# Full-height second query operand in the stick-breaking attention scores, with the phase-one SBUF slots rearranged to hold it

A Trainium2 kernel in Tile, reviewed for correctness before it was run.

## The reference

~~~python
import jax, jax.numpy as jnp
from jax import lax
import numpy as np
D_MODEL = 1024
BATCH = 1
SEQ = 1024
DEPTH = 2
MIX_WIDTH = D_MODEL
LRU_WIDTH = MIX_WIDTH // 2
LRU_HEADS = 8
LRU_HEAD_DIM = LRU_WIDTH // LRU_HEADS
LRU_CONV_WIDTH = 4
LRU_C = 8.0
SB_HEADS = 8
SB_HEAD_DIM = (MIX_WIDTH - LRU_WIDTH) // SB_HEADS
SB_WIDTH = SB_HEADS * SB_HEAD_DIM
Q_BLOCK = 128
IN_PROJ_WIDTH = 2 * LRU_WIDTH + 3 * SB_WIDTH
CONF_WIDTH = D_MODEL
CONF_CONV_WIDTH = 31
D_FF = 4 * D_MODEL
RMS_EPS = 1e-6
LN_EPS = 1e-5
N_EVEN = (DEPTH + 1) // 2
N_ODD = DEPTH // 2
kernel_name = "hybrid_rglru_stickbreak_conformer_trunk"
def rms_norm(x, g):
    xf = x.astype(jnp.float32)
    y = xf * lax.rsqrt(jnp.mean(xf * xf, axis=-1, keepdims=True) + RMS_EPS)
    return (y * g.astype(jnp.float32)).astype(x.dtype)
def layer_norm(x, g, b):
    xf = x.astype(jnp.float32)
    mu = jnp.mean(xf, axis=-1, keepdims=True)
    xc = xf - mu
    var = jnp.mean(xc * xc, axis=-1, keepdims=True)
    y = xc * lax.rsqrt(var + LN_EPS) * g.astype(jnp.float32) + b.astype(jnp.float32)
    return y.astype(x.dtype)
def causal_depthwise_conv(x, w, b):
    K, C = w.shape
    y = lax.conv_general_dilated(
        x, w[:, None, :].astype(x.dtype), window_strides=(1,), padding=[(K - 1, 0)],
        dimension_numbers=('NWC', 'WIO', 'NWC'), feature_group_count=C)
    return y + b
def rg_lru(x, gate_a_w, gate_a_b, gate_x_w, gate_x_b, lam):
    B, S, _ = x.shape
    xh = x.reshape(B, S, LRU_HEADS, LRU_HEAD_DIM)
    r = jax.nn.sigmoid(jnp.einsum('bshi,hij->bshj', xh, gate_a_w).reshape(B, S, LRU_WIDTH) + gate_a_b).astype(jnp.float32)
    i = jax.nn.sigmoid(jnp.einsum('bshi,hij->bshj', xh, gate_x_w).reshape(B, S, LRU_WIDTH) + gate_x_b).astype(jnp.float32)
    log_a = LRU_C * r * jax.nn.log_sigmoid(lam.astype(jnp.float32))
    a = jnp.exp(log_a)
    inp = jnp.sqrt(jnp.maximum(-jnp.expm1(2.0 * log_a), 0.0)) * (i * x.astype(jnp.float32))
    def combine(left, right):
        a_l, b_l = left
        a_r, b_r = right
        return a_l * a_r, a_r * b_l + b_r
    _, h = lax.associative_scan(combine, (a, inp), axis=1)
    return h.astype(x.dtype)
def stick_breaking_attention(q, k, v):
    B, S, H, Dh = q.shape
    scale = Dh ** -0.5
    out_blocks = []
    for blk in range(S // Q_BLOCK):
        q0 = blk * Q_BLOCK
        q1 = q0 + Q_BLOCK
        z = jnp.einsum('bthd,bshd->bhts', q[:, q0:q1].astype(jnp.float32),
                       k[:, :q1].astype(jnp.float32)) * scale
        t_pos = jnp.arange(q0, q1)[:, None]
        s_pos = jnp.arange(q1)[None, :]
        causal = s_pos < t_pos
        log_keep = jnp.where(causal, jax.nn.log_sigmoid(-z), 0.0)
        log_remain = lax.cumsum(log_keep, axis=3, reverse=True) - log_keep
        w = jnp.where(causal, jnp.exp(jax.nn.log_sigmoid(z) + log_remain), 0.0)
        out_blocks.append(jnp.einsum('bhts,bshd->bthd', w, v[:, :q1].astype(jnp.float32)))
    return jnp.concatenate(out_blocks, axis=1).astype(q.dtype)
def lru_sb_mixer(h, w_in, conv_w, conv_b, ga_w, ga_b, gx_w, gx_b, lam, w_out):
    B, S, _ = h.shape
    proj = h @ w_in
    gate, x_rec, q, k, v = jnp.split(
        proj, [LRU_WIDTH, 2 * LRU_WIDTH, 2 * LRU_WIDTH + SB_WIDTH, 2 * LRU_WIDTH + 2 * SB_WIDTH], axis=-1)
    x_rec = causal_depthwise_conv(x_rec, conv_w, conv_b)
    y_lru = jax.nn.gelu(gate) * rg_lru(x_rec, ga_w, ga_b, gx_w, gx_b, lam)
    y_sb = stick_breaking_attention(
        q.reshape(B, S, SB_HEADS, SB_HEAD_DIM),
        k.reshape(B, S, SB_HEADS, SB_HEAD_DIM),
        v.reshape(B, S, SB_HEADS, SB_HEAD_DIM)).reshape(B, S, SB_WIDTH)
    return jnp.concatenate([y_lru, y_sb], axis=-1) @ w_out
def conformer_conv_module(h, pw1_w, pw1_b, dw_w, dw_b, ln_g, ln_b, pw2_w, pw2_b):
    u = h @ pw1_w + pw1_b
    u = u[..., :CONF_WIDTH] * jax.nn.sigmoid(u[..., CONF_WIDTH:])
    u = causal_depthwise_conv(u, dw_w, dw_b)
    u = jax.nn.silu(layer_norm(u, ln_g, ln_b))
    return u @ pw2_w + pw2_b
def sq_relu_mlp(h, w1, w2):
    a = jax.nn.relu(h @ w1)
    return (a * a) @ w2
def setup_inputs(seed: int = 0) -> dict:
    key = jax.random.key(seed)
    ks = iter(jax.random.split(key, 40))
    f32 = jnp.float32
    def nrm(shape, fan_in):
        return jax.random.normal(next(ks), shape, f32) * (fan_in ** -0.5)
    def gain(shape):
        return 1.0 + 0.02 * jax.random.normal(next(ks), shape, f32)
    def bias(shape):
        return 0.02 * jax.random.normal(next(ks), shape, f32)
    x = jax.random.normal(next(ks), (BATCH, SEQ, D_MODEL), f32)
    ev_norm_g = gain((N_EVEN, D_MODEL))
    ev_w_in = nrm((N_EVEN, D_MODEL, IN_PROJ_WIDTH), D_MODEL)
    ev_conv_w = nrm((N_EVEN, LRU_CONV_WIDTH, LRU_WIDTH), LRU_CONV_WIDTH)
    ev_conv_b = bias((N_EVEN, LRU_WIDTH))
    ev_gate_a_w = nrm((N_EVEN, LRU_HEADS, LRU_HEAD_DIM, LRU_HEAD_DIM), LRU_HEAD_DIM)
    ev_gate_a_b = bias((N_EVEN, LRU_WIDTH))
    ev_gate_x_w = nrm((N_EVEN, LRU_HEADS, LRU_HEAD_DIM, LRU_HEAD_DIM), LRU_HEAD_DIM)
    ev_gate_x_b = bias((N_EVEN, LRU_WIDTH))
    u = jax.random.uniform(next(ks), (N_EVEN, LRU_WIDTH), f32, 0.9, 0.999)
    a0 = u ** (1.0 / LRU_C)
    ev_lam = jnp.log(a0) - jnp.log1p(-a0)
    ev_w_out = nrm((N_EVEN, MIX_WIDTH, D_MODEL), MIX_WIDTH)
    od_norm_g = gain((N_ODD, D_MODEL))
    od_pw1_w = nrm((N_ODD, D_MODEL, 2 * CONF_WIDTH), D_MODEL)
    od_pw1_b = bias((N_ODD, 2 * CONF_WIDTH))
    od_dw_w = nrm((N_ODD, CONF_CONV_WIDTH, CONF_WIDTH), CONF_CONV_WIDTH)
    od_dw_b = bias((N_ODD, CONF_WIDTH))
    od_ln_g = gain((N_ODD, CONF_WIDTH))
    od_ln_b = bias((N_ODD, CONF_WIDTH))
    od_pw2_w = nrm((N_ODD, CONF_WIDTH, D_MODEL), CONF_WIDTH)
    od_pw2_b = bias((N_ODD, D_MODEL))
    mlp_norm_g = gain((DEPTH, D_MODEL))
    mlp_w1 = nrm((DEPTH, D_MODEL, D_FF), D_MODEL)
    mlp_w2 = nrm((DEPTH, D_FF, D_MODEL), D_FF)
    final_g = gain((D_MODEL,))
    return {
        "x": x,
        "ev_norm_g": ev_norm_g, "ev_w_in": ev_w_in, "ev_conv_w": ev_conv_w, "ev_conv_b": ev_conv_b,
        "ev_gate_a_w": ev_gate_a_w, "ev_gate_a_b": ev_gate_a_b, "ev_gate_x_w": ev_gate_x_w,
        "ev_gate_x_b": ev_gate_x_b, "ev_lam": ev_lam, "ev_w_out": ev_w_out,
        "od_norm_g": od_norm_g, "od_pw1_w": od_pw1_w, "od_pw1_b": od_pw1_b, "od_dw_w": od_dw_w,
        "od_dw_b": od_dw_b, "od_ln_g": od_ln_g, "od_ln_b": od_ln_b, "od_pw2_w": od_pw2_w,
        "od_pw2_b": od_pw2_b,
        "mlp_norm_g": mlp_norm_g, "mlp_w1": mlp_w1, "mlp_w2": mlp_w2, "final_g": final_g,
    }
def reference(x, ev_norm_g, ev_w_in, ev_conv_w, ev_conv_b, ev_gate_a_w, ev_gate_a_b,
              ev_gate_x_w, ev_gate_x_b, ev_lam, ev_w_out,
              od_norm_g, od_pw1_w, od_pw1_b, od_dw_w, od_dw_b, od_ln_g, od_ln_b,
              od_pw2_w, od_pw2_b, mlp_norm_g, mlp_w1, mlp_w2, final_g):
    for layer in range(DEPTH):
        j = layer // 2
        if layer % 2 == 0:
            h = rms_norm(x, ev_norm_g[j])
            x = x + lru_sb_mixer(h, ev_w_in[j], ev_conv_w[j], ev_conv_b[j], ev_gate_a_w[j],
                                 ev_gate_a_b[j], ev_gate_x_w[j], ev_gate_x_b[j], ev_lam[j],
                                 ev_w_out[j])
        else:
            h = rms_norm(x, od_norm_g[j])
            x = x + conformer_conv_module(h, od_pw1_w[j], od_pw1_b[j], od_dw_w[j], od_dw_b[j],
                                          od_ln_g[j], od_ln_b[j], od_pw2_w[j], od_pw2_b[j])
        h = rms_norm(x, mlp_norm_g[layer])
        x = x + sq_relu_mlp(h, mlp_w1[layer], mlp_w2[layer])
    return rms_norm(x, final_g)
_drawn_inputs = setup_inputs
def setup_inputs(seed=0):
    import zlib
    import numpy as np
    out = dict(_drawn_inputs(seed))
    spreads = {}
    factors = {'ev_norm_g': 3.846,
     'ev_gate_a_b': 8.0,
     'ev_gate_x_b': 8.0,
     'od_norm_g': 107.708,
     'od_pw1_b': 105.272,
     'od_dw_b': 148.272,
     'od_ln_g': 200.0,
     'od_ln_b': 200.0,
     'od_pw2_b': 184.928,
     'final_g': 24.361,
     'mlp_norm_g': 8.0}
    for name, (base, spread) in spreads.items():
        noise = np.random.default_rng([zlib.crc32(name.encode()), seed]).standard_normal(out[name].shape)
        drawn = base * np.exp(spread * noise) if base else spread * noise
        out[name] = __import__('jax').numpy.asarray(drawn.astype(out[name].dtype))
    for name, factor in factors.items():
        out[name] = (out[name] * factor).astype(out[name].dtype)
    return out
~~~

## The kernel before

This version passed the check below.

~~~python
from contextlib import ExitStack, nullcontext
import concourse.bass as bass
import concourse.tile as tile
from concourse import mybir
from concourse.masks import make_identity
from concourse._compat import with_exitstack
F32 = mybir.dt.float32
F32R = mybir.dt.float32r
BF16 = mybir.dt.bfloat16
AF = mybir.ActivationFunctionType
ALU = mybir.AluOpType
PSUM = bass.MemoryType.PSUM
P = 128
D = 1024
S = 1024
C = 512
NCH = S // C
KT = D // P
NH = 2
TT = C // P
FF = 4096
KCONV = 31
HALO = KCONV - 1
G = 4
RMS_EPS = 1e-6
LN_EPS = 1e-5
@with_exitstack
def tile_hybrid_trunk(
    ctx: ExitStack,
    tc: tile.TileContext,
    x_in, ev_norm_g, ev_w_in, ev_conv_w, ev_conv_b, ev_gate_a_w, ev_gate_a_b,
    ev_gate_x_w, ev_gate_x_b, ev_lam, ev_w_out, od_norm_g, od_pw1_w, od_pw1_b,
    od_dw_w, od_dw_b, od_ln_g, od_ln_b, od_pw2_w, od_pw2_b, mlp_norm_g, mlp_w1,
    mlp_w2, final_g, out,
):
    nc = tc.nc
    V, A, T, Q = nc.vector, nc.scalar, nc.tensor, nc.gpsimd
    cp = ctx.enter_context(tc.tile_pool(name="cp", bufs=1))
    hp_ = ctx.enter_context(tc.tile_pool(name="hp", bufs=48))
    wp = ctx.enter_context(tc.tile_pool(name="wp", bufs=4))
    lp = ctx.enter_context(tc.tile_pool(name="lp", bufs=8))
    sp = ctx.enter_context(tc.tile_pool(name="sp", bufs=12))
    ps = ctx.enter_context(tc.tile_pool(name="ps", bufs=2, space=PSUM))
    def ht(name, dt=F32R):
        return hp_.tile([P, C], dt, tag="h", name=name)
    def hf(name):
        return ht(name, F32)
    def xt_(name, dt=F32):
        return ht(name, dt)
    def lt(name):
        return lp.tile([P, HALO + C], F32, tag="l", name=name)
    def mm_ps(name):
        return mmp[0].tile([P, C], F32, tag="mm", bufs=mmp[1], name=name)
    def m1_ps(name):
        return mmp[0].tile([P, C], F32, tag="m1", bufs=2, name=name)
    def tr_ps(name):
        return ps.tile([P, C], F32, tag="tr", bufs=2, name=name)
    ident = cp.tile([P, P], F32, name="ident")
    make_identity(nc, ident)
    ident_b = cp.tile([P, P], BF16, name="ident_b")
    make_identity(nc, ident_b)
    mask = cp.tile([P, P], BF16, name="mask")
    Q.memset(mask, 0.0)
    Q.affine_select(out=mask, in_=mask, pattern=[[-1, P]], compare_op=ALU.is_gt,
                    fill=-1e30, base=0, channel_multiplier=1)
    mhalf = cp.tile([P, 1], F32, name="mhalf")
    Q.memset(mhalf, -0.5)
    waiting, credit = [], [0.0]
    def paced(ins, n):
        credit[0] = credit[0] + n if waiting else 0.0
        while waiting and credit[0] >= 1:
            with tc.issue_after(ins.ins):
                waiting.pop(0)()
            credit[0] -= 1
    def raw_tile(name):
        return wp.tile([P, 2048], F32, tag="raw", bufs=2, name=name)
    def split_w(raw, name):
        hi = wp.tile([P, 1024], F32R, tag="wh", bufs=4, name=f"wh_{name}")
        lo = wp.tile([P, 1024], F32R, tag="wl", bufs=4, name=f"wl_{name}")
        A.copy(hi, raw)
        paced(V.tensor_tensor(lo, raw, hi.bitcast(F32), op=ALU.subtract), 1)
        return hi, lo
    def col_units(w, c0, c1, name):
        raw = raw_tile(f"raw_{name}")
        wk = w.rearrange("(k p) m -> p k m", p=P)
        if c1 == c0 + P:
            r3 = raw.rearrange("p (k m) -> p k m", k=KT)
            nc.sync.dma_start(r3, wk[:, :, c0:c0 + 2 * P])
            srcs = [r3[:, :, i * P:(i + 1) * P] for i in range(2)]
        else:
            r4 = raw.rearrange("p (i k m) -> p i k m", i=2, k=KT)
            srcs = [r4[:, i] for i in range(2)]
            for r, c in zip(srcs, (c0, c1)):
                nc.sync.dma_start(r, wk[:, :, c:c + P])
        def unit(i):
            hi = wp.tile([P, KT, P], F32R, tag="wh", bufs=4, name=f"wh_{name}{i}")
            lo = wp.tile([P, KT, P], F32R, tag="wl", bufs=4, name=f"wl_{name}{i}")
            A.copy(hi, srcs[i])
            paced(V.tensor_tensor(lo, srcs[i], hi.bitcast(F32), op=ALU.subtract), 2)
            return hi, lo
        return unit
    def row_load(w, k0, c0, name):
        raw = raw_tile(f"raw_{name}")
        ks = [k0 + i for i in range(4)] if isinstance(k0, int) else list(k0)
        i = 0
        while i < 4:
            n = 1
            while i + n < 4 and ks[i + n] == ks[i] + n:
                n += 1
            nc.sync.dma_start(raw[:, i * C:(i + n) * C].rearrange("p (k m) -> p k m", k=n),
                              w[ks[i] * P:(ks[i] + n) * P, c0:c0 + C].rearrange("(k p) m -> p k m", p=P))
            i += n
        return raw
    def row_unit(raw, i, name):
        hi, lo = split_w(raw[:, i * 1024:(i + 1) * 1024], f"{name}{i}")
        return [(hi[:, j * C:(j + 1) * C], lo[:, j * C:(j + 1) * C]) for j in range(2)]
    def row_units(w, k0, c0, name):
        raw = row_load(w, k0, c0, name)
        return row_unit(raw, 0, name) + row_unit(raw, 1, name)
    def mm3(acc, prs):
        n = len(prs)
        for i, ((lh, ll), (rh, rl)) in enumerate(prs):
            T.matmul(acc, ll, rh, start=(i == 0), stop=False)
            T.matmul(acc, lh, rl, start=False, stop=False)
            T.matmul(acc, lh, rh, start=False, stop=(i == n - 1))
    def colmm(acc, unit, hT):
        hi, lo = unit
        mm3(acc, [((hi[:, k, :], lo[:, k, :]), hT[k]) for k in range(KT)])
    def split(src, name):
        hi, lo = ht(f"{name}h"), ht(f"{name}l")
        A.copy(hi, src)
        V.tensor_tensor(lo, src, hi.bitcast(F32), op=ALU.subtract)
        return hi, lo
    def rstd_of(xt, junk, name, vector=False):
        rs = sp.tile([P, 1], F32, tag="rs", name=f"rs_{name}")
        if vector:
            st = sp.tile([P, NH, 6], F32, tag="st", name=f"nst_{name}")
            for h in range(NH):
                V.bn_stats(st[:, h, :], xt[h])
            mv = sp.tile([P, 2], F32, tag="mv", name=f"nmv_{name}")
            V.bn_aggr(mv, st)
            V.scalar_tensor_tensor(rs, mv[:, 0:1], mv[:, 0:1], mv[:, 1:2], op0=ALU.mult, op1=ALU.add)
            Q.tensor_scalar(rs, rs, RMS_EPS, None, op0=ALU.add)
        else:
            ss = sp.tile([P, 2], F32, tag="ss", name=f"ss_{name}")
            for h in range(NH):
                A.activation(junk, xt[h], AF.Square, accum_out=ss[:, h:h + 1])
            Q.tensor_tensor(rs, ss[:, 0:1], ss[:, 1:2], op=ALU.add)
            Q.tensor_scalar(rs, rs, 1.0 / D, RMS_EPS, op0=ALU.mult, op1=ALU.add)
        Q.tensor_tensor(rs, rs, mhalf, op=ALU.pow)
        return rs
    def norm(xt, g, g0, temp, name):
        res = []
        for _ in norm_parts(xt, g, g0, temp, name, TT, res):
            pass
        return res
    def norm_parts(xt, g, g0, temp, name, nt, res):
        rs = []
        for t0 in range(0, TT, nt):
            ts = slice(t0 * P, (t0 + nt) * P)
            for h in range(NH):
                xn = [temp(f"xn_{name}{h}{t}")[:, :C] for t in range(t0, t0 + nt)]
                for t in range(t0, t0 + nt):
                    if h == 0:
                        rs.append(rstd_of(xt[t], xn[t - t0], f"{name}{t}", name == "e0" and t % 2 == 1))
                    V.tensor_scalar(xn[t - t0], xt[t][h], rs[t], None, op0=ALU.mult)
                for kk in range(KT // NH):
                    k = h * (KT // NH) + kk
                    pt = tr_ps(f"nps_{name}{k}")[:, :nt * P]
                    for i in range(nt):
                        T.transpose(pt[:, i * P:(i + 1) * P], xn[i][:, kk * P:(kk + 1) * P], ident)
                    if t0 == 0:
                        res.append((ht(f"hh_{name}{k}"), ht(f"hl_{name}{k}")))
                    hi, lo = res[k]
                    gk = vec(g, g0 + k)
                    ins = A.activation(hi[:, ts], pt, AF.Identity, scale=gk)
                    ins2 = V.scalar_tensor_tensor(lo[:, ts], pt, gk, hi[:, ts].bitcast(F32), op0=ALU.mult,
                                                  op1=ALU.subtract)
                    yield ins, ins2
    def load_x(c, temp, name, ts=range(TT)):
        xt = []
        for t in ts:
            r = (c * TT + t) * P
            hs = [temp(f"{name}{c}{t}{h}") for h in range(NH)]
            for h in range(NH):
                nc.sync.dma_start(hs[h], x_in[0, r:r + P, h * C:(h + 1) * C])
            xt.append(hs)
        return xt
    def rows_into_x(acts, ws, h, xt, name):
        for t in range(TT):
            acc = mm_ps(f"o_{name}{t}")
            mm3(acc, [((a[0][:, t * P:(t + 1) * P], a[1][:, t * P:(t + 1) * P]), w)
                      for a, w in zip(acts, ws)])
            paced(V.tensor_tensor(xt[t][h], acc, xt[t][h], op=ALU.add), 1.5)
    def mlp(layer, hT, xt, name):
        acts, units = {}, {}
        def m1(f):
            if f % 2 == 0:
                units[f] = units[f + 1] = col_units(mlp_w1[layer], f * P, (f + 1) * P, f"w1{name}{f}")
            acc = m1_ps(f"m1_{name}{f}")
            colmm(acc, units[f](f % 2), hT)
            r = bt(f"r_{name}{f}")
            A.activation(r, acc, AF.Relu)
            hi, lo = bt(f"ah_{name}{f}", F32R), bt(f"al_{name}{f}", F32R)
            A.activation(hi, r, AF.Square)
            A.activation(r, r, AF.Square)
            paced(V.tensor_tensor(lo, r, hi.bitcast(F32), op=ALU.subtract), 2.5)
            acts[f] = (hi, lo)
        def m2(g, h):
            ws = row_units(mlp_w2[layer], g * G, h * C, f"w2{name}{g}{h}")
            rows_into_x([acts[g * G + i] for i in range(G)], ws, h, xt, f"{name}{g}{h}")
        NF = FF // P
        order = [(m1, f) for f in range(G)]
        for g in range(NG):
            n = (g + 1) * G
            order += [(m1, n)] if n < NF else []
            order += [(m2, g, 0), (m2, g, 1)]
            order += [(m1, f) for f in range(n + 1, min(n + G, NF))]
        return [(i, lambda s=s: s[0](*s[1:])) for i, s in enumerate(order)]
    NG = FF // (G * P)
    w_in = ev_w_in[0]
    y = [[None] * KT for _ in range(NCH)]
    dp = ctx.enter_context(tc.tile_pool(name="dp", bufs=1, space=bass.MemoryType.DRAM))
    with tc.tile_pool(name="p1", bufs=1) as p1, tc.tile_pool(name="ps1", bufs=1, space=PSUM) as ps1:
        mmp = (ps1, 2)
        def qt(name):
            return p1.tile([P, C], F32R, tag="q", bufs=7, name=name)
        def rt(name):
            return p1.tile([P, C], F32, tag="r", bufs=3, name=name)
        def at(name):
            return p1.tile([P, C + 8], F32, tag="a", bufs=6, name=name)
        def yt(name):
            return p1.tile([P, C], F32, tag="y", bufs=2, name=name)
        vecs = {}
        def load_vecs(groups, dma, name):
            rows = [(nm, ap.rearrange("a (k p) -> (a k) p", p=P)) for nm, ap in groups]
            nrow = sum(r.shape[0] for _, r in rows)
            t = cp.tile([P, nrow], F32, name=f"vec{name}")
            raw, off = lt(f"vraw{name}"), 0
            for nm, ap in rows:
                n = ap.shape[0]
                dma(raw[off:off + n, :P], ap)
                vecs[nm] = (t, off)
                off += n
            pt = tr_ps(f"vecps{name}")
            T.transpose(pt[:, :nrow], raw[:nrow, :P], ident[:nrow, :nrow])
            V.tensor_copy(t, pt[:, :nrow])
        def vec(nm, i):
            t, off = vecs[nm]
            return t[:, off + i:off + i + 1]
        NB = 2
        xa = load_x(0, xt_, "xa", range(NB))
        load_vecs([("ev_g", ev_norm_g)], nc.scalar.dma_start, "e")
        wraw = [row_load(w_in, 0, 2048, "v0")]
        xa += load_x(0, xt_, "xa", range(NB, TT))
        wraw.append(row_load(w_in, 4, 2048, "v1"))
        xa2 = load_x(1, xt_, "xa")
        vt, wv, hT = [], [], [[]]
        def v_cols(c, ts=range(TT)):
            for t in ts:
                acc = mm_ps(f"v{c}{t}")
                mm3(acc, [((hT[c][k][0][:, t * P:(t + 1) * P], hT[c][k][1][:, t * P:(t + 1) * P]), wv[k])
                          for k in range(KT)])
                v_ = xt_(f"vt{c}{t}")
                A.copy(v_, acc)
                vt.append(v_)
        for i, (ins, ins2) in enumerate(norm_parts(xa, "ev_g", 0, at, "e0", NB, hT[0])):
            if i < KT and i % 2 == 0:
                with ExitStack() as st:
                    if i >= KT // 2:
                        st.enter_context(tc.issue_after(ins.ins))
                        st.enter_context(tc.issue_after(ins2.ins))
                    wv.extend(row_unit(wraw[i // 4], i // 2 % 2, f"v{i // 4}"))
            if i % KT == KT - 1:
                v_cols(0, range(i // KT * NB, (i // KT + 1) * NB))
        hT.append(norm(xa2, "ev_g", 0, at, "e1"))
        v_cols(1)
        load_vecs([("conv_b", ev_conv_b), ("ga_b", ev_gate_a_b), ("gx_b", ev_gate_x_b), ("lam", ev_lam),
                   ("conv_w", ev_conv_w[0]), ("od_g", od_norm_g), ("mlp_g", mlp_norm_g),
                   ("pw1_b", od_pw1_b), ("dw_b", od_dw_b), ("ln_g", od_ln_g), ("ln_b", od_ln_b)],
                  nc.sync.dma_start, "r")
        dwT = cp.tile([P, KCONV * KT], F32, name="dwT")
        nr = KCONV * KT // 2
        dw_rows = od_dw_w[0].rearrange("t (k p) -> (t k) p", p=P)
        for h in range(2):
            draw = lt(f"draw{h}")
            nc.sync.dma_start(draw[:nr, :P], dw_rows[h * nr:(h + 1) * nr])
            pt = tr_ps("dwps")
            T.transpose(pt[:, :nr], draw[:nr, :P], ident[:nr, :nr])
            V.tensor_copy(dwT[:, h * nr:(h + 1) * nr], pt[:, :nr])
        lam = vecs["lam"][0][:, vecs["lam"][1]:vecs["lam"][1] + 4]
        lc = [cp.tile([P, 4], F32, name=f"lc{i}") for i in range(6)]
        V.tensor_scalar(lc[0], lam, -1.0, None, op0=ALU.mult)
        V.tensor_tensor(lc[0], lc[0], lam, op=ALU.min)
        V.memset(lc[1], 2.718281828459045)
        Q.tensor_tensor(lc[1], lc[1], lc[0], op=ALU.pow)
        V.tensor_scalar(lc[2], lc[1], 2.0, None, op0=ALU.add)
        V.reciprocal(lc[3], lc[2])
        V.tensor_tensor(lc[2], lc[1], lc[3], op=ALU.mult)
        V.tensor_tensor(lc[3], lc[2], lc[2], op=ALU.mult)
        V.tensor_scalar(lc[4], lc[3], 1.0 / 17.0, None, op0=ALU.mult)
        for d in (15.0, 13.0, 11.0, 9.0, 7.0, 5.0, 3.0):
            V.scalar_tensor_tensor(lc[4], lc[4], 1.0 / d, lc[3], op0=ALU.add, op1=ALU.mult)
        V.scalar_tensor_tensor(lc[4], lc[4], 1.0, lc[2], op0=ALU.add, op1=ALU.mult)
        V.tensor_scalar(lc[5], lam, 0.0, 4.0, op0=ALU.min, op1=ALU.mult)
        c4 = cp.tile([P, 4], F32, name="c4")
        V.scalar_tensor_tensor(c4, lc[4], -8.0, lc[5], op0=ALU.mult, op1=ALU.add)
        gaw, gxw = [p1.tile([P, 4, P], F32, name=n) for n in ("gaw", "gxw")]
        for gw, src in ((gaw, ev_gate_a_w), (gxw, ev_gate_x_w)):
            Q.memset(gw, 0.0)
            s4 = src[0].rearrange("(c h) i j -> h i c j", h=2)
            for h in range(2):
                nc.sync.dma_start(gw[h * 64:(h + 1) * 64, :, h * 64:(h + 1) * 64], s4[h])
        last = [None] * 4
        LAST = (3, 7)
        SETS = ((0, 1, 2, 4), (3, 5, 6, 7))
        def keep(c, k, t):
            y[c][k] = t
            if k not in LAST:
                y[c][k] = dp.tile([P, C], F32, name=f"yd{c}{k}")
                nc.sync.dma_start(y[c][k], t)
        def lru(m, xr, gt):
            xc = [lt(f"xc{m}{c}")[:, :C] for c in range(NCH)]
            nt, ig = [None] * NCH, [None] * NCH
            def decay(c):
                A.activation(xc[c], xr[c][:, 3:3 + C], AF.Identity, bias=vec("conv_b", m),
                             scale=vec("conv_w", 12 + m))
                for k in range(3):
                    V.scalar_tensor_tensor(xc[c], xr[c][:, k:k + C], vec("conv_w", 4 * k + m), xc[c],
                                           op0=ALU.mult, op1=ALU.add)
                pr = tr_ps(f"pr{m}{c}")
                T.matmul(pr, gaw[:, m, :], xc[c], start=True, stop=True)
                nt[c] = rt(f"nt{m}{c}")
                A.activation(nt[c], pr, AF.Sigmoid, bias=vec("ga_b", m))
                A.activation(nt[c], nt[c], AF.Tanh, scale=c4[:, m:m + 1])
                return A.activation(nt[c], nt[c], AF.Relu, scale=-1.0)
            def gate(c):
                pi = tr_ps(f"pi{m}{c}")
                T.matmul(pi, gxw[:, m, :], xc[c], start=True, stop=True)
                ig[c] = rt(f"ig{m}{c}")
                A.activation(ig[c], pi, AF.Sigmoid, bias=vec("gx_b", m))
                V.tensor_tensor(ig[c], ig[c], xc[c], op=ALU.mult)
            def gelu(c):
                gl = xc[c]
                A.activation(gl, gt[c], AF.Square, scale=0.044715 ** 0.5)
                V.scalar_tensor_tensor(gl, gl, 1.0, gt[c], op0=ALU.add, op1=ALU.mult)
                A.activation(gl, gl, AF.Tanh, scale=0.7978845608028654)
                V.scalar_tensor_tensor(gt[c], gl, 1.0, gt[c], op0=ALU.add, op1=ALU.mult)
            def scan(c):
                sq = xr[c][:, :C]
                A.activation(nt[c], nt[c], AF.Identity, bias=1.0)
                rc = xc[c]
                for b in range(4):
                    V.reciprocal(rc[:, b * P:(b + 1) * P], nt[c][:, b * P:(b + 1) * P])
                A.activation(nt[c], rc, AF.Identity, bias=-1.0, scale=2.0)
                V.scalar_tensor_tensor(sq, rc, 2.0, sq, op0=ALU.mult, op1=ALU.mult)
                V.tensor_tensor(ig[c], ig[c], sq, op=ALU.mult)
                hh = rc
                V.tensor_tensor_scan(hh, nt[c], ig[c], 0.0 if c == 0 else last[m], op0=ALU.mult, op1=ALU.add)
                if c < NCH - 1:
                    last[m] = sp.tile([P, 1], F32, tag=f"lh{m}", bufs=1, name=f"lh{m}{c}")
                    Q.tensor_copy(last[m], hh[:, C - 1:C])
                V.scalar_tensor_tensor(gt[c], gt[c], 0.5, hh, op0=ALU.mult, op1=ALU.mult)
                keep(c, m, gt[c])
            with tc.high_priority(offset=140):
                decay(0)
                gate(0)
                ins = decay(1)
            with tc.issue_after(ins.ins):
                for c in range(NCH):
                    A.activation(xr[c][:, :C], nt[c], AF.Sqrt)
            gelu(0)
            scan(0)
            gate(1)
            gelu(1)
            scan(1)
        def lru_cols(m):
            u = col_units(w_in, 512 + m * P, m * P, f"xg{m}")
            xr, gt = [], []
            for i in range(2):
                un = u(i)
                for c in range(NCH):
                    acc = mm_ps(f"xg{i}{m}{c}")
                    colmm(acc, un, hT[c])
                    t_ = lt(f"xgt{i}{m}{c}")
                    if i == 0:
                        A.copy(t_[:, 3:3 + C], acc)
                        if c == 0:
                            Q.memset(t_[:, 0:3], 0.0)
                        else:
                            Q.tensor_copy(t_[:, 0:3], xr[0][:, C:C + 3])
                        xr.append(t_)
                    else:
                        A.copy(t_[:, :C], acc)
                        gt.append(t_[:, :C])
            lru(m, xr, gt)
        def attention(c, hp, q1, q2, ks):
            av = ps1.tile([P, C], F32, tag="av", bufs=1, name=f"av{hp}{c}")
            order = None
            for tt in range(TT):
                n = (c * TT + tt + 1) * P
                carry = [None, None]
                hi_s = n
                while hi_s > 0:
                    lo_s = (hi_s - 1) // C * C
                    w = hi_s - lo_s
                    nb = w // P
                    diag = hi_s == n
                    wts = []
                    for j in range(2):
                        hs = slice(j * 64, j * 64 + 64)
                        nm = f"{c}{hp}{tt}{j}{lo_s}"
                        z = ps1.tile([P, C], F32, tag="z", bufs=3, name=f"z{nm}")
                        ts_, k_ = slice(tt * P, (tt + 1) * P), ks[lo_s // C][j]
                        with tc.high_priority(offset=1000):
                            T.matmul(z[:, :w], q1[j][:, ts_], k_[:, :w], start=True, stop=False)
                            T.matmul(z[:, :w], q2[hs, ts_], k_[hs, :w], start=False, stop=not diag)
                            if diag:
                                T.matmul(z[:, w - P:w], ident_b, mask, start=False, stop=True)
                        ke = at(f"ke{nm}")
                        with tc.high_priority(offset=1000):
                            A.activation(ke[:, :w], z[:, :w], AF.Sigmoid, scale=-0.125)
                            A.activation(z[:, :w], z[:, :w], AF.Sigmoid, scale=0.125)
                        ini = 1.0 if diag else carry[j]
                        if diag:
                            Q.memset(ke[:, w:w + 1], 1.0)
                        else:
                            Q.tensor_copy(ke[:, w:w + 1], ini)
                        V.tensor_tensor_scan(ke[:, :w][:, ::-1], ke[:, :w][:, ::-1], ke[:, :w][:, ::-1],
                                             ini, op0=ALU.mult, op1=ALU.bypass)
                        if lo_s > 0:
                            carry[j] = sp.tile([P, 1], F32, tag="carry", bufs=6, name=f"ca{nm}")
                            V.tensor_copy(carry[j], ke[:, 0:1])
                        V.tensor_tensor(ke[:, :w], z[:, :w], ke[:, 1:w + 1], op=ALU.mult)
                        pt = tr_ps(f"wt{nm}")
                        with tc.high_priority(offset=1000):
                            for b in range(nb):
                                T.transpose(pt[:, b * P:(b + 1) * P], ke[:, b * P:(b + 1) * P], ident)
                        A.copy(ke[:, :w], pt[:, :w])
                        wts.append(ke)
                    with tc.issue_after(order) if order is not None else nullcontext():
                        for b in range(nb):
                            for j in range(2):
                                hc = (2 * hp + j) * 64
                                ins = T.matmul(av[j * 64:j * 64 + 64, tt * P:(tt + 1) * P],
                                               vt[lo_s // P + b][:, hc:hc + 64], wts[j][:, b * P:(b + 1) * P],
                                               start=(diag and b == 0), stop=(lo_s == 0 and b == nb - 1))
                    order = ins.ins
                    hi_s = lo_s
            ys = yt(f"yt{hp}{c}")
            V.tensor_copy(ys, av)
            keep(c, 4 + hp, ys)
        def qk_cols(hp):
            u = col_units(w_in, 1024 + hp * P, 1536 + hp * P, f"qk{hp}")
            half = [slice(0, 64), slice(64, 128)]
            q1, q2, ks = [[], []], [], [[], []]
            un = u(0)
            for c in range(NCH):
                acc = mm_ps(f"q{hp}{c}")
                colmm(acc, un, hT[c])
                q1[c] = [qt(f"q1{hp}{c}{j}") for j in range(2)]
                q2.append(qt(f"q2{hp}{c}"))
                for j in range(2):
                    a, b = half[j], half[1 - j]
                    A.copy(q1[c][j][a], acc[a])
                    A.copy(q1[c][j][b], acc[a])
                    V.tensor_tensor(q2[c][a], acc[a], q1[c][j][a].bitcast(F32), op=ALU.subtract)
            un = u(1)
            for c in range(NCH):
                acc = mm_ps(f"k{hp}{c}")
                colmm(acc, un, hT[c])
                ks[c] = [xt_(f"ks{hp}{c}{j}", F32R) for j in range(2)]
                for j in range(2):
                    a, b = half[j], half[1 - j]
                    A.copy(ks[c][j][a], acc[a])
                    V.tensor_tensor(ks[c][j][b], acc[a], ks[c][j][a].bitcast(F32), op=ALU.subtract)
            for c in range(NCH):
                attention(c, hp, q1[c], q2[c], ks)
        for i in range(4):
            lru_cols(i)
            qk_cols(i)
        def out_proj(cs, i, h):
            ws = row_units(ev_w_out[0], SETS[i], h * C, f"wo{cs[0]}{i}{h}")
            for c in cs:
                rows_into_x([y[c][k] for k in SETS[i]], ws, h, x[c], f"wo{h}{c}")
        def split_y(i):
            for k in SETS[i]:
                for c in range(NCH):
                    if k not in LAST:
                        t_ = hf(f"yr{c}{k}")
                        nc.sync.dma_start(t_, y[c][k])
                        y[c][k] = t_
            for k in SETS[i]:
                for c in range(NCH):
                    y[c][k] = split(y[c][k], f"y{c}{k}")
        split_y(0)
        x = [load_x(c, xt_, "xr") for c in range(NCH)]
        for h in range(NH):
            out_proj((0, 1), 0, h)
        split_y(1)
        for h in range(NH):
            out_proj((0,), 1, h)
        hm = [norm(x[0], "mlp_g", 0, at, "m0")]
        for h in range(NH):
            out_proj((1,), 1, h)
    p2 = ctx.enter_context(tc.tile_pool(name="p2", bufs=1))
    ps2 = ctx.enter_context(tc.tile_pool(name="ps2", bufs=1, space=PSUM))
    mmp = (ps2, 4)
    def bt(name, dt=F32):
        return p2.tile([P, C], dt, tag="b", bufs=11, name=name)
    def ct(name):
        return p2.tile([P, C], F32, tag="c", bufs=9, name=name)
    halo = cp.tile([P, KT, HALO], F32, name="halo")
    def pw1(c, h1, u, cv, mps):
        w = od_pw1_w[0]
        for mp in mps:
            un = [col_units(w, D + m * P, m * P, f"pw{c}{m}") for m in (2 * mp, 2 * mp + 1)]
            for i in range(2):
                m = mp * 2 + i
                n = f"{c}{m}"
                acc = m1_ps(f"pg{n}")
                colmm(acc, un[i](0), h1)
                sg = bt(f"sg{n}")
                A.activation(sg, acc, AF.Sigmoid, bias=vec("pw1_b", KT + m))
                acc = m1_ps(f"pv{n}")
                colmm(acc, un[i](1), h1)
                t_ = lt(f"u{n}")
                ins = V.scalar_tensor_tensor(t_[:, HALO:], acc, vec("pw1_b", m), sg, op0=ALU.add, op1=ALU.mult)
                if c == 0:
                    Q.memset(t_[:, :HALO], 0.0)
                else:
                    V.tensor_copy(t_[:, :HALO], halo[:, m, :])
                if c < NCH - 1:
                    V.tensor_copy(halo[:, m, :], t_[:, C:])
                u.append(t_)
                paced(ins, 7)
            conv(c, (2 * mp, 2 * mp + 1), u, cv)
    def conv(c, ms, u, cv):
        for m in ms:
            o = ct(f"cv{c}{m}")
            A.activation(o, u[m][:, HALO:], AF.Identity, bias=vec("dw_b", m),
                         scale=dwT[:, HALO * KT + m:HALO * KT + m + 1])
            cv.append(o)
        for k in range(HALO):
            for m in ms:
                waiting.append(lambda k=k, m=m: V.scalar_tensor_tensor(
                    cv[m], u[m][:, k:k + C], dwT[:, k * KT + m:k * KT + m + 1], cv[m],
                    op0=ALU.mult, op1=ALU.add))
    def layer_norm(c, cv, s):
        xh = []
        def normed(t):
            st = sp.tile([P, NH, 6], F32, tag="st", name=f"st{c}{t}")
            pts = []
            for h in range(NH):
                pt = tr_ps(f"lt{c}{t}{h}")
                for kk in range(4):
                    T.transpose(pt[:, kk * P:(kk + 1) * P], cv[h * 4 + kk][:, t * P:(t + 1) * P], ident)
                V.bn_stats(st[:, h, :], pt)
                pts.append(pt)
            mv = sp.tile([P, 2], F32, tag="mv", name=f"mv{c}{t}")
            V.bn_aggr(mv, st)
            rs = sp.tile([P, 1], F32, tag="rs", name=f"lr{c}{t}")
            Q.tensor_scalar(rs, mv[:, 1:2], LN_EPS, None, op0=ALU.add)
            Q.tensor_tensor(rs, rs, mhalf, op=ALU.pow)
            nb = sp.tile([P, 1], F32, tag="nb", name=f"nb{c}{t}")
            V.scalar_tensor_tensor(nb, mv[:, 0:1], -1.0, rs, op0=ALU.mult, op1=ALU.mult)
            hs = []
            for h in range(NH):
                o = lt(f"xh{c}{t}{h}")[:, :C]
                A.activation(o, pts[h], AF.Identity, bias=nb, scale=rs)
                hs.append(o)
            xh.append(hs)
        def back(m):
            h, kk = divmod(m, 4)
            pt = tr_ps(f"lb{c}{m}")
            for t in range(TT):
                T.transpose(pt[:, t * P:(t + 1) * P], xh[t][h][:, kk * P:(kk + 1) * P], ident)
            sg = ct(f"ls{c}{m}")
            A.activation(sg, pt, AF.Sigmoid, bias=vec("ln_b", m), scale=vec("ln_g", m))
            v_ = ct(f"lv{c}{m}")
            A.activation(v_, pt, AF.Identity, bias=vec("ln_b", m), scale=vec("ln_g", m))
            V.tensor_tensor(v_, v_, sg, op=ALU.mult)
            s.append(split(v_, f"s{c}{m}"))
        return [lambda t=t: normed(t) for t in range(TT)] + [lambda m=m: back(m) for m in range(KT)]
    def pw2_bias(c):
        for h in range(NH):
            bb = ct(f"pw2b{c}{h}")
            nc.sync.dma_start(bb, od_pw2_b[:, h * C:(h + 1) * C].to_broadcast((P, C)))
            for t in range(TT):
                Q.tensor_tensor(x[c][t][h], x[c][t][h], bb, op=ALU.add)
    def pw2(c, s, kg, h):
        ws = row_units(od_pw2_w[0], kg * 4, h * C, f"q2{c}{kg}{h}")
        rows_into_x(s[kg * 4:kg * 4 + 4], ws, h, x[c], f"q2{c}{kg}{h}")
    def finish(c):
        fg = [ct(f"fg{c}{h}") for h in range(NH)]
        for h in range(NH):
            nc.sync.dma_start(fg[h], final_g[h * C:(h + 1) * C].rearrange("(a d) -> a d", a=1).to_broadcast((P, C)))
        for t in range(TT):
            o = [ct(f"fo{c}{t}{h}") for h in range(NH)]
            rs = rstd_of(x[c][t], o[0], f"f{c}{t}")
            r = (c * TT + t) * P
            for h in range(NH):
                V.scalar_tensor_tensor(o[h], x[c][t][h], rs, fg[h], op0=ALU.mult, op1=ALU.mult)
                nc.sync.dma_start(out[0, r:r + P, h * C:(h + 1) * C], o[h])
    def steps(todo, n=None, between=()):
        between = list(between)
        while between and waiting:
            waiting.pop(0)()
        n = 1000 if n is None else 1 if n < 0 else 7 + n * (G + 2)
        while todo and todo[0][0] <= n:
            todo.pop(0)[1]()
            if between:
                between.pop(0)()
        for st in between:
            st()
    hm.append(None)
    a0 = mlp(0, hm[0], x[0], "a0")
    steps(a0, -1)
    hm[1] = norm(x[1], "mlp_g", 0, ct, "m1")
    steps(a0)
    b0 = mlp(0, hm[1], x[1], "b0")
    steps(b0, -1)
    h1a = norm(x[0], "od_g", 0, ct, "oa")
    pw2_bias(0)
    steps(b0, 0)
    ua, ub, ca, cb, sa, sb = [], [], [], [], [], []
    pw1(0, h1a, ua, ca, range(KT // 2))
    steps(b0, 5)
    steps(b0, None, layer_norm(0, ca, sa))
    pw2(0, sa, 0, 0)
    h1b = norm(x[1], "od_g", 0, ct, "ob")
    pw2(0, sa, 0, 1)
    pw2(0, sa, 1, 0)
    pw2(0, sa, 1, 1)
    pw1(1, h1b, ub, cb, [0])
    h2a = norm(x[0], "mlp_g", KT, ct, "ma")
    pw2_bias(1)
    pw1(1, h1b, ub, cb, range(1, KT // 2))
    a1 = mlp(1, h2a, x[0], "a1")
    steps(a1, 4)
    steps(a1, 6, layer_norm(1, cb, sb))
    for kg in range(2):
        for h in range(NH):
            pw2(1, sb, kg, h)
    h2b = norm(x[1], "mlp_g", KT, ct, "mb")
    steps(a1)
    finish(0)
    b1 = mlp(1, h2b, x[1], "b1")
    steps(b1)
    finish(1)
_INS = ["x", "ev_norm_g", "ev_w_in", "ev_conv_w", "ev_conv_b", "ev_gate_a_w", "ev_gate_a_b",
        "ev_gate_x_w", "ev_gate_x_b", "ev_lam", "ev_w_out", "od_norm_g", "od_pw1_w", "od_pw1_b",
        "od_dw_w", "od_dw_b", "od_ln_g", "od_ln_b", "od_pw2_w", "od_pw2_b", "mlp_norm_g",
        "mlp_w1", "mlp_w2", "final_g"]
_OUTS = [((1, 1024, 1024), "float32")]
def kernel(**inputs):
    import numpy as _np
    import concourse.bacc as _bacc
    import concourse.tile as _tile
    from concourse import mybir as _mybir
    from concourse.bass_utils import run_bass_kernel_spmd as _run
    nc = _bacc.Bacc("TRN2", target_bir_lowering=False, num_devices=1)
    arrays, args = {}, []
    for name in _INS:
        a = _np.ascontiguousarray(inputs[name])
        arrays[f"in_{name}_dram"] = a
        args.append(nc.dram_tensor(f"in_{name}_dram", a.shape, _mybir.dt.from_np(a.dtype), kind="ExternalInput").ap())
    for i, (shape, dtype) in enumerate(_OUTS):
        dt = _mybir.dt.from_np(_np.dtype(dtype))
        args.append(nc.dram_tensor(f"out_{i}_dram", shape, dt, kind="ExternalOutput").ap())
    with _tile.TileContext(nc, schedule_with_timeline_sim=True) as tc:
        tile_hybrid_trunk(tc, *args)
    r = _run(nc, [arrays], core_ids=[0])
    got = tuple(r.results[0][f"out_{i}_dram"] for i in range(len(_OUTS)))
    return got[0]
~~~

## The change

The low-order correction to the attention scores now contracts over all 128 partitions instead of a 64-partition half. Each head of a pair gets its own `q2` tile, which holds the low part of the query on the head's half and zeros on the other half. Both score matmuls then read the whole stacked key tile `k_` with the same array shape. To pay for the extra tiles, the `q` tag grows to 8 slots and the attention output tiles move into the `r` tag, which grows to 4, so phase one uses the same amount of SBUF.

~~~diff
--- before.py
+++ after.py
@@ -223,15 +223,15 @@
     dp = ctx.enter_context(tc.tile_pool(name="dp", bufs=1, space=bass.MemoryType.DRAM))
     with tc.tile_pool(name="p1", bufs=1) as p1, tc.tile_pool(name="ps1", bufs=1, space=PSUM) as ps1:
         mmp = (ps1, 2)
         def qt(name):
-            return p1.tile([P, C], F32R, tag="q", bufs=7, name=name)
+            return p1.tile([P, C], F32R, tag="q", bufs=8, name=name)
         def rt(name):
-            return p1.tile([P, C], F32, tag="r", bufs=3, name=name)
+            return p1.tile([P, C], F32, tag="r", bufs=4, name=name)
         def at(name):
             return p1.tile([P, C + 8], F32, tag="a", bufs=6, name=name)
         def yt(name):
-            return p1.tile([P, C], F32, tag="y", bufs=2, name=name)
+            return p1.tile([P, C], F32, tag="r", bufs=4, name=name)
         vecs = {}
         def load_vecs(groups, dma, name):
             rows = [(nm, ap.rearrange("a (k p) -> (a k) p", p=P)) for nm, ap in groups]
             nrow = sum(r.shape[0] for _, r in rows)
@@ -407,15 +407,14 @@
                     nb = w // P
                     diag = hi_s == n
                     wts = []
                     for j in range(2):
-                        hs = slice(j * 64, j * 64 + 64)
                         nm = f"{c}{hp}{tt}{j}{lo_s}"
                         z = ps1.tile([P, C], F32, tag="z", bufs=3, name=f"z{nm}")
                         ts_, k_ = slice(tt * P, (tt + 1) * P), ks[lo_s // C][j]
                         with tc.high_priority(offset=1000):
                             T.matmul(z[:, :w], q1[j][:, ts_], k_[:, :w], start=True, stop=False)
-                            T.matmul(z[:, :w], q2[hs, ts_], k_[hs, :w], start=False, stop=not diag)
+                            T.matmul(z[:, :w], q2[j][:, ts_], k_[:, :w], start=False, stop=not diag)
                             if diag:
                                 T.matmul(z[:, w - P:w], ident_b, mask, start=False, stop=True)
                         ke = at(f"ke{nm}")
                         with tc.high_priority(offset=1000):
@@ -458,14 +457,15 @@
             for c in range(NCH):
                 acc = mm_ps(f"q{hp}{c}")
                 colmm(acc, un, hT[c])
                 q1[c] = [qt(f"q1{hp}{c}{j}") for j in range(2)]
-                q2.append(qt(f"q2{hp}{c}"))
+                q2.append([qt(f"q2{hp}{c}{j}") for j in range(2)])
                 for j in range(2):
                     a, b = half[j], half[1 - j]
+                    Q.memset(q2[c][j][b].bitcast(F32), 0.0)
                     A.copy(q1[c][j][a], acc[a])
                     A.copy(q1[c][j][b], acc[a])
-                    V.tensor_tensor(q2[c][a], acc[a], q1[c][j][a].bitcast(F32), op=ALU.subtract)
+                    V.tensor_tensor(q2[c][j][a], acc[a], q1[c][j][a].bitcast(F32), op=ALU.subtract)
             un = u(1)
             for c in range(NCH):
                 acc = mm_ps(f"k{hp}{c}")
                 colmm(acc, un, hT[c])
~~~

## The check

The check is the build for the chip, then a run in the instruction-level simulator with its race detector on. The run must end, and the outputs must be finite and agree with the reference within bounds. The ways it can end:

A. it passes
B. a data race: two accesses to the same memory (SBUF, PSUM or DRAM) that nothing orders, a PSUM bank conflict among them
C. a semaphore race: a wait that different increments can meet, or an increment or clear that is not ordered with a wait and can change what the wait sees
D. deadlock or hang: instructions wait on each other for ever, whether the build finds the cycle, the simulator stops, or the run times out
E. NaN or inf turns up in an output or on the way
F. wrong values: finite, but they differ from the reference by more than the check allows
G. a read of memory that was never written or still holds another tile's data, or an access out of bounds
H. the build refuses the kernel: no space, an operand or instruction that the hardware rules do not allow, or a check of the builder such as low-precision accumulation
I. the chip stops the program with an error

## The review, before the run

**Algebra of the scores.** `ks[c][j]` holds the rounded key on half `a` and its remainder on half `b`. `q1[c][j]` holds the rounded query on both halves, so the first matmul gives qh·kh + qh·kl. The old second matmul gave ql·kh over `hs`, which equals `half[j]`, the same `a`. The new one gives ql·kh + 0·kl. Both halves of `ks` are written and finite, so the zero half adds exactly nothing. Numerics are unchanged.

**Initialisation.** All 128 partitions of `q2[c][j]` are now read. Half `b` comes from `Q.memset(q2[c][j][b].bitcast(F32), 0.0)` and half `a` from `V.tensor_tensor(q2[c][j][a], ...)`. For j=0 these are 64–127 and 0–63, and for j=1 the reverse. There is no hole.

**Ordering of the two writers.** GpSimd and VectorE write disjoint partitions of one reused slot, so neither orders the other. Both must wait for the old tile's readers. Tile already handles two such engines on one reused tile: `A.copy(t_[:, 3:3 + C], acc)` with `Q.memset(t_[:, 0:3], 0.0)`, and `ke[:, :w]` with `Q.memset(ke[:, w:w + 1], 1.0)`. Both patterns were in the version that passed. The matmul reads both halves and so waits for both writers.

**Slots of tag `q`.** One `qk_cols` call makes 4 `q1` and 4 `q2` tiles, which is exactly 8. The next pair's tiles wait only for matmuls in the previous pair's `attention`, all earlier in the code. There is less prefetch room than before (6 of 7), but no cycle.

**Slots of tag `r`.** `lru` writes nt0, ig0 and nt1, then ig1 after `scan(0)` has finished with nt0 and ig0. At most 3 are live in code order. Each `yt` tile is freed by its DMA in `keep`, except k=7. Those two (hp=3, c=0 and 1) live until `split_y(1)`, but `lru(3)` comes before `qk_cols(3)` and no later `rt` exists. That leaves 2 of 4 held, with `p1` still open.

**High priority against shared-tag order.** `decay` in `lru(i+1)` runs under `high_priority(offset=140)`, and its `nt` tile now queues behind `yt` of pair i. That can delay it but not block it for ever. Its `pr` tile already queues behind attention's `wt` tiles in tag `tr`, and `yt` needs nothing from a later `lru`.

**Space.** The changes are +1 `q`, +1 `r` and −2 `y`, all [128, 512] at 4 bytes, so the net is zero. The two kinds of tile now in `r` have equal shape and dtype.

**PSUM.** The `z` group keeps its flags: `start=True`, then the correction, then the mask on diagonal blocks. Output region and bank are the same, and contraction height does not touch `has_written`. `V.tensor_tensor` still has one PSUM input (`acc[a]`) and one SBUF input starting on the same partitions.

**Python names.** `q2.append([...])` makes `q2[c]` a list, passed as `q2[c]` and indexed `q2[j]`. The deleted `hs` was used only by the replaced matmul.

**Least trusted place.** The memset writes an F32R tile through an F32 view, and an F32R matmul then consumes it. Every other write to an F32R matmul operand here goes out as F32R (`A.copy(hi, ...)`, the subtractions into `lo`, the `hi[:, ts]` activation). A builder rule demanding that such operands be written as F32R would refuse this line. Zero needs no rounding, so the simulated value is safe either way. The existing code only reads through `.bitcast(F32)`, so it gives no precedent for a write. No rule shown forbids it, and an F32 memset starting at partition 0 or 64 is otherwise ordinary.

Chances: A 0.66, B 0.03, C 0.01, D 0.05, E 0.01, F 0.03, G 0.02, H 0.18, I 0.01.

Forecast: A

## The result

The version passed the check. It also gave the right result on a Trainium2 chip.

## An earlier try

An earlier version of this change deadlocked:

~~~text
DeadlockException: Deadlock detected!
Tile hl_oa7_7131 (needed by I-7133, InstTensorScalarPtr from kernel.py::177) is waiting for a slot of tag 'h' of pool 'hp' (bufs=47); all of that tag's slots are held by hh_m10_4703, hh_m11_4712, hh_m12_4721, hh_m13_4730, hh_m14_4747, hh_m15_4756, hh_m16_4765, hh_m17_4774, hh_oa0_7059, hh_oa1_7068, hh_oa2_7077, hh_oa3_7086, hh_oa4_7103, hh_oa5_7112, hh_oa6_7121, hh_oa7_7130, hl_m10_4704, hl_m11_4713, hl_m12_4722, hl_m13_4731, hl_m14_4748, hl_m15_4757, hl_m16_4766, hl_m17_4775, hl_oa0_7060, hl_oa1_7069, hl_oa2_7078, hl_oa3_7087, hl_oa4_7104, hl_oa5_7113, hl_oa6_7122, xr000_3877, xr001_3878, xr0 [cut]
Tile wh_pw020_7571 (needed by I-7573, InstTensorCopy from kernel.py::98) is waiting for a slot of tag 'wh' of pool 'wp' (bufs=4); all of that tag's slots are held by wh_pw000_7433, wh_pw001_7464, wh_pw010_7497, wh_pw011_7528.
Tile raw_pw04_7724 (needed by I-7725, InstDMACopy from kernel.py::94) is waiting for a slot of tag 'raw' of pool 'wp' (bufs=2); all of that tag's slots are held by raw_pw02_7564, raw_pw03_7567.
[cut]
~~~

From that version to this one:

~~~diff
--- before.py
+++ after.py
@@ -36,7 +36,7 @@
     nc = tc.nc
     V, A, T, Q = nc.vector, nc.scalar, nc.tensor, nc.gpsimd
     cp = ctx.enter_context(tc.tile_pool(name="cp", bufs=1))
-    hp_ = ctx.enter_context(tc.tile_pool(name="hp", bufs=47))
+    hp_ = ctx.enter_context(tc.tile_pool(name="hp", bufs=48))
     wp = ctx.enter_context(tc.tile_pool(name="wp", bufs=4))
     lp = ctx.enter_context(tc.tile_pool(name="lp", bufs=8))
     sp = ctx.enter_context(tc.tile_pool(name="sp", bufs=12))
@@ -226,11 +226,11 @@
         def qt(name):
             return p1.tile([P, C], F32R, tag="q", bufs=8, name=name)
         def rt(name):
-            return p1.tile([P, C], F32, tag="r", bufs=3, name=name)
+            return p1.tile([P, C], F32, tag="r", bufs=4, name=name)
         def at(name):
             return p1.tile([P, C + 8], F32, tag="a", bufs=6, name=name)
         def yt(name):
-            return p1.tile([P, C], F32, tag="y", bufs=2, name=name)
+            return p1.tile([P, C], F32, tag="r", bufs=4, name=name)
         vecs = {}
         def load_vecs(groups, dma, name):
             rows = [(nm, ap.rearrange("a (k p) -> (a k) p", p=P)) for nm, ap in groups]
~~~

## Which parts matter

Each of these was run through the same check:

- the change without its part at lines 227 to 229 (from `return p1.tile([P, C], F32R, tag="q", bufs=7, name=name)`) of the kernel before: was refused by the build ("AssertionError: In a pool, same tags must have the same bufs, align_bytes and offset, but bufs 4 != 3 or align_bytes 32 != 32 or offset None != None for r /   line 481, in tile_hybrid_trunk: qk_cols(i) /   line 478, in qk_cols: attention(c, hp, q1[c], q2[c], ks)")
- the change without its part at lines 233 to 233 (from `return p1.tile([P, C], F32, tag="y", bufs=2, name=name)`) of the kernel before: was refused by the build ("ValueError: Not enough space for pool "p1" with 44.1875 kb per partition, max_allocated=0 in MemoryType.SB. There was 40.71875 kb per partition left /   Pool allocated at kernel.py:224 /   line 672, in kernel: tile_hybrid_trunk(tc, *args)")

## Why

**The zero half of the second operand.** The new matmul `T.matmul(z[:, :w], q2[j][:, ts_], k_[:, :w], start=False, stop=not diag)` reads all 128 partitions of `q2[j]`.
- Half `a` comes from `V.tensor_tensor(q2[c][j][a], ...)` and half `b` from `Q.memset(q2[c][j][b].bitcast(F32), 0.0)`. Together they cover the tile for both values of `j`.
- The key tile holds the high part on `a` and the remainder on `b`, both written, so the product is ql·kh plus an exact zero.
- Leaving out the memset, or aiming it at `a` after the subtraction, would spoil this: in both cases half `b` would be read unwritten, and in the second the correction would be wiped out as well. Neither slip was run.

**Two writers of one slot.** GpSimd and VectorE write disjoint partitions of a reused slot, and the matmul reads both. Nothing in the kernel's code orders the two writers against each other, and nothing needs to. Tile makes each wait for the old tile's readers and makes the matmul wait for both. The pass with the race detector on bears this out.

**The F32 memset into an F32R tile.** The build accepted it, and the result was right.

**Space in `p1`.** Each `q`, `r` or `y` slot takes 2 kb per partition.
- With `q` 8, `r` 4, `y` 2, `a` 6 and the two gate tiles, the sum is 16 + 8 + 4 + 12.1875 + 4 = 44.1875 kb. That is the figure in the refusal when the `yt` part was left out, against 40.71875 kb left.
- Moving `yt` into `r` removes 4 kb and gives 40.1875 kb, which is also the size of the kernel before. About 0.53 kb is spare, less than one slot.

**The shared tag.** `rt` and `yt` both name tag `r`, so both must say the same `bufs`, here 4. With the part at lines 227 to 229 left out, the build refused with "bufs 4 != 3". That run stops before any question of whether 7 `q` slots would have been enough.

**Slots of `r` over time.** `lru` has at most three `rt` tiles live in code order. A `yt` is released by the DMA in `keep`, except the two for k=7. Those last until `split_y(1)`, and no `rt` comes after them. The build found no cycle.

**Slots of `h`: the earlier try.** That version paid for the eighth `q` slot by lowering `hp` to 47.
- When `norm(x[0], "od_g", 0, ct, "oa")` fills, 16 tiles of `x`, 16 of `hm[1]` and 16 of `oa` are live, which is exactly 48. With 47, the last, `hl_oa7`, found no slot.
- In code order, the `norm` comes first, then `steps(b0, 0)`, then `pw1(0, h1a, ...)`, then `steps(b0, 5)`. The `hm[1]` tiles are released only by the `m1` steps of `b0`, the last of which come after `pw1`.
- Those steps need `wh` and `raw` slots. `wh` was full of `wh_pw…` tiles, and the listed `raw` slots were held by `raw_pw02` and `raw_pw03`.
- The `pw1` matmuls need `hl_oa7`, so the cycle closes. Tags are served in code order, so the later `b0` steps cannot go ahead of `pw1`.
- The final version puts back 48 and finds the 2 kb inside `p1`.

**Not settled.** No run isolates the memset or tries `q` at 7 with matching `r` counts. None measures how far queueing `nt` behind `yt` delays `lru`.

## On a chip

The Trainium skill's page "PSUM — Partial Sum Buffer" gives two engines reading one PSUM bank and quadrant at once as an error, mostly with wrong data; here `A.copy(q1[c][j][b], acc[a])` and the VectorE subtraction both read `acc[a]`, as they did before the change. Tile serialises two engines' accesses to one bank of a PSUM tile, and the check, which counts a PSUM bank conflict as a data race, found none. The Trainium2 run gave the right result, which speaks for that run only.

## The review in hindsight

The forecast was right. Two steps decided it. One was coverage: "Half `b` comes from" the memset and half `a` from the subtraction, checked for both values of `j`. The other was the slot account: "+1 `q`, +1 `r` and −2 `y`", which the refusal at 44.1875 kb confirms, since dropping the two `y` slots is what makes the pool fit.

The review was also right that a `yt` in tag `r` does not block `nt` for ever: the build found no deadlock. The delay it spoke of was not measured. It set 0.18 on a refusal, and named the F32 memset into an F32R tile as the least trusted place. The build accepted the line, and the review had correctly noted that no rule shown forbade it.

The space check compares before with after and finds a net of zero, which was enough, since the kernel before fitted. Adding up the pool's tags gives 40.1875 kb for both.

## What to carry to other kernels

When a change needs one more slot, add up every tag of the pool in bytes, and before taking the slot from another pool count that pool's peak of live tiles at its busiest place in code order: here 48 were live, and 47 deadlocked far from the changed lines. When two helper functions share a tag of one pool, give them the same `bufs`, because the build refuses unequal ones. When a matmul operand is widened to partitions it did not read before, find the writer of every added partition.
